# A change to a kernel

A Trainium2 kernel in raw Bass. Each change is traced through the code before it is run; then its result is given, and at the end why.

## The inputs

From the reference program:

~~~python
D_MODEL = 1024
BATCH = 1
SEQ = 1024
DEPTH = 1
DEC_BATCH = 8
DEC_SEQ = 16
PAST_LEN = 256
CHUNK = 64
EPS = 1e-6
SSM_HEADS = 32
SSM_HEADDIM = 64
D_INNER = SSM_HEADS * SSM_HEADDIM
D_STATE = 128
SSM_GROUPS = 8
HEADS_PER_GROUP = SSM_HEADS // SSM_GROUPS
CONV_W = 4
CONV_DIM = D_INNER + 2 * SSM_GROUPS * D_STATE
GROUP_NORM_DIM = D_INNER // SSM_GROUPS
N_HEADS = 16
N_KV = 4
HEAD_DIM = 64
Q_PER_KV = N_HEADS // N_KV
WINDOW = 128
WIN_CHUNKS = WINDOW // CHUNK
ATTN_DIM = N_HEADS * HEAD_DIM
KV_DIM = N_KV * HEAD_DIM
ATTN_SCALE = HEAD_DIM ** -0.5
PEER_HEADS = 8
N_KEYS = 128
N_EXPERTS = N_KEYS * N_KEYS
PEER_TOPK = 16
D_KEY = 256
D_HALF = D_KEY // 2
PEER_BLOCK = 256
OFF_XBC = D_INNER
OFF_DT = OFF_XBC + CONV_DIM
OFF_Q = OFF_DT + SSM_HEADS
OFF_K = OFF_Q + ATTN_DIM
OFF_V = OFF_K + KV_DIM
OFF_GATE = OFF_V + KV_DIM
IN_DIM = OFF_GATE + 2 * D_MODEL
kernel_name = "hybrid_ssd_swa_peer_stream_step"
~~~

The reference program's inputs, by name, type and shape:

~~~text
x_prompt: float32 [1, 1024, 1024]
x_sample: float32 [8, 16, 1024]
cache_attn_k: float32 [1, 8, 128, 4, 64]
cache_attn_v: float32 [1, 8, 128, 4, 64]
state_conv: float32 [1, 8, 3, 4096]
state_ssm: float32 [1, 8, 32, 64, 128]
c_prompt: float32 [1, 1024]
c_sample: float32 [8, 1024]
ada_w: float32 [1, 1024, 6144]
ada_b: float32 [1, 6144]
norm1_g: float32 [1, 1024]
w_in: float32 [1, 1024, 9760]
conv_w: float32 [1, 4, 4096]
conv_b: float32 [1, 4096]
dt_bias: float32 [1, 32]
a_log: float32 [1, 32]
d_skip: float32 [1, 32]
ssm_norm_g: float32 [1, 2048]
attn_sinks: float32 [1, 16]
w_branch_ssm: float32 [1, 2048, 1024]
w_branch_attn: float32 [1, 1024, 1024]
w_out: float32 [1, 1024, 1024]
norm2_g: float32 [1, 1024]
peer_wq: float32 [1, 1024, 2048]
peer_keys: float32 [1, 8, 2, 128, 128]
peer_u: float32 [1, 16384, 1024]
peer_v: float32 [1, 16384, 1024]
final_g: float32 [1024]
~~~

## The kernel

This version passes the check below. Parts that the changes do not touch are left out, as marked.

~~~python
import concourse.bass as bass
from concourse import mybir
from contextlib import ExitStack
P = 128
D = 1024
KD = D // P
SEQ = 1024
NB, TS = 8, 16
T = SEQ + NB * TS
NT = T // P
HALF = P // 2
NC_ = 1 + NB
EPS = 1e-6
COLS = ((0, 512), (512, 512), (1024, 128))
TB = 1536
CW = T // 3
DT = 5
ST = NT - DT
TD = DT * P
HW = TD // 2
TG_ = T - TD
H, HD, N = 32, 64, 128
G, R = 8, 4
INNER, CONV = H * HD, H * HD + 2 * G * N
TAPS = 4
NKV, QH, DH = 4, 4, 64
ATTN, KV = NKV * QH * DH, NKV * DH
PAST, CHUNK, N_KEYS = 128, 64, 128
PH, TOPK = 8, 16
HK = PH * TOPK
MZ, MG, MQ, MK, MX = INNER // P, 2 * D // P, ATTN // P, KV // P, CONV // P
TZ, TG, TQ = 0, MZ, MZ + MG
TK = TQ + MQ
NPLAIN = TK + MK
# ... lines 35 to 41 left out
ds = bass.ds
START = 1
C_ID, C_ONE, C_TRI, C_STRI, C_NEG, C_AM, C_IOTA, C_BM = 0, 128, 256, 512, 768, 1024, 1280, 1408
# ... lines 45 to 47 left out
    def __init__(self, eng, sem, per_turn=0, turn=0, before=0):
        self.eng, self.sem, self.per_turn, self.turn = eng, sem, per_turn, turn
        self.before = self.n = before
# ... lines 51 to 60 left out
def open_(nc, ctx):
# ... lines 62 to 67 left out
    def sb(name, shape, dt=F32):
        return ctx.enter_context(nc.sbuf_tensor(name, shape, dt))
    def pb(name, shape):
        return ctx.enter_context(nc.psum_tensor(name, shape, F32))
    def sem(name, n=None, at=START):
        got = [nc.alloc_semaphore(name if n is None else f"{name}{i}") for i in range(n or 1)]
        held.extend(got)
        for s in got:
            if at:
                nc.gpsimd.sem_inc(s, at)
        return got[0] if n is None else got
# ... lines 79 to 82 left out
def phase_modulation(nc, io, per):
    M = 2 * KD
    MB = 4
    with ExitStack() as ctx:
        sb, pb, sem = open_(nc, ctx)
        c = sb("cond", [P, KD, NC_])
        cs, bias, g1 = per["cond"], per["ada_b"], per["norm_g"]
        w = sb("ada_ring", [P, 2, MB, KD, P])
        raw = sb("mod_raw", [P, M, NC_])
        ps = pb("mod_psum", [P, 2, 512])
        consts_in, small_in, c_silu = sem("mod_consts_in"), sem("mod_small_in"), sem("mod_c_silu")
        w_in, mm, copied = sem("mod_w_in", 2), sem("mod_mm", 2), sem("mod_copied", 2)
# ... lines 95 to 136 left out
    for which, at in ((0, KD), (1, 4 * KD)):
# ... lines 138 to 181 left out
def phase_norm1(nc, io, per, hi, lo):
    with ExitStack() as ctx:
        sb, pb, sem = open_(nc, ctx)
        x = sb("n1_x", [P, KD, T])
        sq, tmp, rstd, out = sb("n1_sq", [P, 2, T]), sb("n1_tmp", [P, 2, T]), sb("n1_rstd", [P, T]), sb("n1_out", [P, 2, T])
        ps = pb("n1_ps", [P, TB])
        x_in = sem("n1_x_in")
# ... lines 189 to 203 left out
SPLIT = ((0, 0), (0, 1), (1, 0))
def product3(nc, ps, w, x, kt):
    for k in range(kt):
        for a, b in SPLIT:
            for c in range(3):
                last = nc.tensor.matmul(ps[:, c, 0:CW], w[a][:, k], x[b][:, k, c * CW:(c + 1) * CW],
                                        start=(k == 0 and (a, b) == SPLIT[0]), stop=(k == kt - 1 and (a, b) == SPLIT[-1]))
# ... lines 211 to 218 stand in the diff
        sb, pb, sem = open_(nc, ctx)
        w = sb("pr_w", [P, 2, KD, P])
        w2 = [sb("pr_w_" + n, [P, 2, KD, P], F32R) for n in ("hi", "lo")]
        wvd2 = [sb("pr_wvd_" + n, [P, KD, KV + H], F32R) for n in ("hi", "lo")]
        o = sb("pr_out", [P, 2, T])
        raw = sb("pr_raw", [P, 2, PADP + NB * PADS])
# ... lines 225 to 234 left out
        wm, mod_raw = sb("pr_wmod", [P, 2, KD, P]), sb("pr_mod_raw", [P, MODS, NC_])
        wm_in, mod_mm, mod_r, mod_added = sem("pr_wmod_in", 2), sem("pr_mod_mm", 2), sem("pr_mod_r", 2), sem("pr_mod_added")
        pm = pv[:, :, KV + H:KV + H + NC_]
        small_in, wvd_in = sem("pr_small_in"), sem("pr_wvd_in")
        w_hi, w_lo, wvd_hi, wvd_lo = sem("pr_w_hi", 2), sem("pr_w_lo", 2), sem("pr_wvd_hi"), sem("pr_wvd_lo")
        w_in, mm = sem("pr_w_in", 2), sem("pr_mm", 2)
        evac, stored = sem("pr_evac", 2), sem("pr_stored", 2)
# ... lines 242 to 246 left out
        @block.sync
        def _(sp):
# ... lines 249 to 265 stand in the diff
            sp.dma_start(io["v_sample"][:], vd[:, NT - 1, 0:KV]).then_inc(vstored, 16)
            for s in range(2):
                sp.wait_ge(tail_done[s], XT + START)
# ... lines 269 to 273 left out
        def _(pe):
            pe.wait_ge(wvd_lo, 1 + START)
            for t in range(NT):
                if t >= 2:
                    pe.wait_ge(vcopied, t - 1 + START)
                for k in range(KD):
                    for a, b in SPLIT:
                        last = nc.tensor.matmul(pv[:, t % 2, 0:KV + H], h[a][:, k, t * P:(t + 1) * P], wvd2[b][:, k],
                                                start=(k == 0 and (a, b) == SPLIT[0]), stop=(k == KD - 1 and (a, b) == SPLIT[-1]))
                last.then_inc(vmm, 1)
            def tile(i, s):
                pe.wait_ge(w_lo[s], i + 1 + START)
# ... lines 286 to 300 stand in the diff
            act.wait_ge(w_in[s], i * 16 + 16 + START)
            act.wait_ge(mm[s], i + START)
            nc.scalar.copy(w2[0][:, s], w[:, s]).then_inc(w_hi[s], 1)
        def rest_of_weights(dve, i, s):
            dve.wait_ge(w_hi[s], i + 1 + START)
            nc.vector.tensor_tensor(w2[1][:, s], w[:, s], w2[0][:, s].bitcast(F32), ALU.subtract).then_inc(w_lo[s], 1)
        @block.scalar
        def _(act):
            act.wait_ge(wvd_in, 16 + START)
# ... lines 310 to 316 stand in the diff
                        act.wait_ge(mm[s], i + 1 + START)
                        act.wait_ge(stored[s], i * 16 + START)
# ... lines 319 to 325 stand in the diff
                nc.scalar.copy(cut(raw[:, s, TAPS - 1:TAPS - 1 + 2 * CW]), ps[:, s, 0:2, 0:CW])
                nc.scalar.copy(raw[:, s, TAPS - 1 + 2 * CW:PADP], ps[:, s, 2, 0:SEQ - 2 * CW])
                nc.scalar.copy(raw[:, s, PADP:].rearrange("p (b t) -> p b t", t=PADS)[:, :, TAPS - 1:],
                               ps[:, s, 2, SEQ - 2 * CW:CW].rearrange("p (b t) -> p b t", t=TS)).then_inc(evac[s], 1)
                if more:
                    round_weights(act, i + (turns + 1), s)
            def give_xbc(i, s):
                act.wait_ge(conv_ready[s], i + 1 + START)
                act.wait_ge(stored[s], (i + turns) * 16 + START)
                nc.scalar.activation(o[:, s], acc2[:, s], ACT.Silu).then_inc(silu_done[s], 1)
                act.wait_ge(silu_done[s], i + 1 + START)
                act.dma_start(scr["xbc"][ds(i * 2 + s, 1)].rearrange("m p t -> p (m t)"), o[:, s]).then_inc(stored[s], 16)
# ... lines 338 to 349 left out
            for s in range(2):
                act.wait_ge(stored[s], (turns + XT) * 16 + START)
        @block.vector
        def _(dve):
            dve.wait_ge(wvd_hi, 1 + START)
            nc.vector.tensor_tensor(wvd2[1][:], wvd[:], wvd2[0][:].bitcast(F32), ALU.subtract).then_inc(wvd_lo, 1)
            for s in range(2):
                rest_of_weights(dve, 0, s)
            for t in range(NT):
                dve.wait_ge(vmm, t + 1 + START)
# ... lines 360 to 371 stand in the diff
                dve.wait_ge(mod_r[s], MODS // 2 + START)
            finish_modulation(nc, dve, per, mod_raw, MOD, MOD + MODS, mod_added)
            def convolve(i, more):
                ch = Steps(dve, chains, 12, i, before=1)
                for s in range(2):
                    if more:
                        rest_of_weights(dve, i + (turns + 1), s)
                    rp, rs = raw[:, s, 0:PADP], raw[:, s, PADP:].rearrange("p (b t) -> p b t", t=PADS)
                    dve.wait_ge(evac[s], i + turns + 1 + START)
# ... lines 381 to 404 left out
def phase_decay(nc, io, per, scr, vec):
    NP8 = NT - 1
    with ExitStack() as ctx:
        sb, pb, sem = open_(nc, ctx)
# ... lines 409 to 415 left out
        tri = [per["const"][:, C_TRI + n * P:C_TRI + (n + 1) * P] for n in range(2)]
# ... lines 417 to 440 left out
        def _(act):
            act.wait_ge(loaded, 32 + START)
            nc.scalar.activation(rate[:], rows[:, 1], ACT.Exp).then_inc(exped, 1)
            act.wait_ge(chain, 3 + START)
            nc.scalar.activation(t2[:], t1[:], ACT.Exp).then_inc(exped, 1)
# ... lines 446 to 448 left out
            nc.scalar.activation(toend[:], ps[:, 1, 0:NT * H].rearrange("p (t h) -> p t h", t=NT), ACT.Exp).then_inc(ended, 1)
        @block.tensor
        def _(pe):
            pe.wait_ge(chain, 6 + START)
            for b, (m, x) in enumerate(((tri, na), (stri, a))):
# ... lines 454 to 485 stand in the diff
        xdt_r, bk_r, seg_r, ea_r, dec_r, mt_r, cts_r = (sem("sd_" + n, 2) for n in ("xdtr", "bkr", "segr", "ear", "decr", "mtr", "ctsr"))
        y_r, s_r, y_read, h_done = (sem("sd_" + n, 2) for n in ("yr", "sr", "yread", "hdone"))
        xeb_r, sb_r, sb_done = (sem("sd_" + n, 2) for n in ("xebr", "sbr", "sbdone"))
        sq_r, var_r, root_r = (sem("sd_" + n) for n in ("sqr", "varr", "rootr"))
        y_out, y_st, hs_st, hp_st = sem("sd_yout", 2), sem("sd_yst", 2), sem("sd_hsst"), sem("sd_hpst")
        yg_r = sem("sd_yg")
# ... lines 492 to 494 left out
        tri = [per["const"][:, C_TRI + n * P:C_TRI + (n + 1) * P] for n in range(2)]
# ... lines 496 to 499 left out
        def previous(i, s, c):
            k = s * NT + c - 1
            return k % 2, i * (CH // 2) + k // 2 + 1
        SEMS_OF = (NB // 2, NB // 2 - 1)
        def sample_states_done(eng, i, s):
            q, u, _, _ = chunk(s, LAST)
            for e in range(2):
# ... lines 507 to 512 stand in the diff
            with eng.Fori(1, G // 2) as i:
                group(i, 0, (i - 1, 1))
                group(i, 1, (i, 0))
        @block.sync
        def _(sp):
            sp.dma_start(skip[:], io["d_skip"][:]).then_inc(small, 16)
            sp.dma_start(gain[:], io["ssm_g"][:]).then_inc(small, 16)
            with sp.Fori(0, G // 2) as i:
                for s in range(2):
                    g = i * 2 + s
                    sp.wait_ge(y_out[s], i + START)
# ... lines 524 to 534 stand in the diff
            def prepare(i, s, c):
# ... lines 536 to 542 stand in the diff
                pe.wait_ge(mt_r[q], u + START)
                for j in range(2):
# ... lines 545 to 555 stand in the diff
                pe.wait_ge(mt_r[q], u + 1 + START)
                pe.wait_ge(xdt_r[q], u + 1 + START)
                pe.wait_ge(cts_r[q], u + 1 + START)
                pe.wait_ge(y_read[q], u + START)
                pe.wait_ge(h_done[q], u + START)
                if c == LAST:
                    pe.wait_ge(h_in, i * 32 + (s + 1) * 16 + START)
                elif c > 0:
                    pq, n = previous(i, s, c)
                    pe.wait_ge(h_done[pq], n + START)
                for r in range(R):
# ... lines 567 to 573 left out
                    last = mm(o, xdt[:, q, r * HD:(r + 1) * HD], mt[:, q, r], start=(c == 0), stop=True, skip_group_check=(c == LAST))
                last.then_inc(y_r[q], 1)
                pe.wait_ge(bk_r[q], u + 1 + START)
                if c < LAST:
                    mm(psY[:, q, 256:512], bk[:, q], xe[:, q], start=True, stop=True).then_inc(s_r[q], 1)
                    return
                for b in range(NB):
# ... lines 581 to 598 stand in the diff
            def group(i, s, before):
                prepare(i, s, 0)
# ... lines 601 to 624 stand in the diff
                    act.wait_ge(tr[q], u + 1 + START)
                    act.wait_ge(s_r[q], u + START)
                    act.wait_ge(xdt_r[q], u + 1 + START)
                    nc.scalar.copy(bk[:, q], psT[:, q, 2 * P:3 * P]).then_inc(bk_r[q], 1)
                    act.wait_ge(cum[q], u + 1 + START)
# ... lines 630 to 653 stand in the diff
            act.wait_ge(hp_st, G * 16 + START)
        @block.gpsimd
        def _(pool):
            with pool.Fori(0, G // 2) as i:
                for s in range(2):
                    for c in range(NT):
                        q, u, ms, at = chunk(s, c)
                        u = i * (CH // 2) + u
# ... lines 662 to 668 stand in the diff
            v = nc.vector
            PER = 2 * (2 + (LAST - 1) + NB + 1)
# ... lines 671 to 689 stand in the diff
                    u = i * (CH // 2) + u
                    scaled = lambda out, kind: v.tensor_tensor(
# ... lines 692 to 698 stand in the diff
                    scaled(xdt, 2)
                    scaled(xe, 3).then_inc(xdt_r[q], 1)
                def masked(c):
                    q, u, ms, at = chunk(s, c)
# ... lines 703 to 705 left out
                    dve.wait_ge(y_r[q], u + START)
                    v.tensor_tensor(mt[:, q], dec[:, q], psT[:, q, 3 * P:4 * P].unsqueeze(1).to_broadcast([P, R, P]), ALU.mult).then_inc(mt_r[q], 1)
                def after(c):
                    q, u, ms, at = chunk(s, c)
                    u = i * (CH // 2) + u
                    dve.wait_ge(y_r[q], u + 1 + START)
# ... lines 712 to 720 left out
                    elif c < LAST:
                        hv = hp[:].rearrange("p (r d) -> p r d", d=HD)
                        pq, n = previous(i, s, c)
                        dve.wait_ge(h_done[pq], n + START)
                        ch.link(v.tensor_tensor(hv, hv, ea[:, q, :, P - 1:P].to_broadcast([P, R, HD]), ALU.mult))
                        v.tensor_tensor(hp[:], hp[:], psY[:, q, 256:512], ALU.add).then_inc(h_done[q], 1)
                    else:
                        dve.wait_ge(xdt_r[q], u + 1 + START)
                        dve.wait_ge(h_in, g * 16 + 16 + START)
                        def rows_of(b):
                            e, n = b % 2, b // 2
                            dve.wait_ge(sb_r[e], g * SEMS_OF[e] + n + START)
                            v.tensor_scalar(xeb[:, e], xe[:, q], per["const"][:, C_BM + b:C_BM + b + 1], None, ALU.mult).then_inc(xeb_r[e], 1)
                        def update(b):
                            e, n = b % 2, b // 2
                            hv = h0[:, b].rearrange("p (r d) -> p r d", d=HD)
                            ch.link(v.tensor_tensor(hv, hv, ea[:, q, :, b * TS + TS - 1:(b + 1) * TS].to_broadcast([P, R, HD]), ALU.mult))
                            if b < NB - 1:
# ... lines 739 to 745 stand in the diff
                                rows_of(b + 1)
                            update(b)
                before(0)
                masked(0)
                for c in range(NT):
# ... lines 751 to 763 stand in the diff
            ch.close()
            with dve.Fori(1, G // 2) as i:
                ch = Steps(dve, chain, PER, i, before=-1)
# ... lines 767 to 770 left out
def phase_attention(nc, io, per, scr):
    SCALE = DH ** -0.5
    LAST = NT - 1
    K2 = 2 * P
    with ExitStack() as ctx:
        sb, pb, sem = open_(nc, ctx)
# ... lines 777 to 821 left out
        def _(pe):
            mm = nc.tensor.matmul
            def scores(i, s, c):
# ... lines 825 to 829 left out
                if c < LAST:
                    lo = P if c == 0 else 0
                    for r in range(QH):
                        last = mm(psS[:, q, r, lo:K2], qT[:, s, r, c * P:(c + 1) * P], kT[:, s, (c - 1) * P + lo:(c + 1) * P], start=True, stop=True)
                else:
                    pe.wait_ge(qs_r[s], i + 1 + START)
                    for b in range(NB):
                        at = slice(SEQ + b * TS, SEQ + (b + 1) * TS)
# ... lines 838 to 974 left out
def phase_split_product(nc, io, per, name, src, weights, kt, extras, scale, dst):
    with ExitStack() as ctx:
        sb, pb, sem = open_(nc, ctx)
        x = [sb(f"{name}_x_{n}", [P, kt, T], F32R) for n in ("hi", "lo")]
        w = [sb(f"{name}_w_{n}", [P, 2, kt, P], F32R) for n in ("hi", "lo")]
        w_new = sb(f"{name}_w_new", [P, kt, P])
        ex = sb(f"{name}_extras", [P, len(extras), T])
        out = sb(f"{name}_out", [P, 2, T])
        g1 = sb(f"{name}_gate", [P, 2, NC_])
        ps = pb(f"{name}_ps", [P, 2, 3, 512])
# ... lines 985 to 990 stand in the diff
        block = begin(nc, ctx)
        @block.sync
        def _(sp):
            def load_weights(i, s):
                sp.wait_ge(w_lo[1 - s], i + s + START)
                sp.dma_start(w_new[:], weights[ds(i * 2 + s, 1)].rearrange("m p k c -> p (m k) c")).then_inc(w_in[s], 16)
            def load_extras(i, s):
                sp.wait_ge(done[1 - s], i + s + START)
                for n, tile in enumerate(extras):
                    sp.dma_start(ex[:, n], tile(i * 2 + s)).then_inc(ex_in[s], 16)
            load_weights(0, 0)
            for k in range(kt):
                if k >= 2:
                    sp.wait_ge(x_lo, k - 1 + START)
                sp.dma_start(out[:, k % 2], src[k]).then_inc(x_in[k % 2], 16)
# ... lines 1006 to 1013 left out
        def _(act):
            def high_weights(i, s):
# ... lines 1016 to 1021 stand in the diff
            high_weights(0, 0)
            for k in range(kt):
                act.wait_ge(x_in[k % 2], k // 2 * 16 + 16 + START)
                nc.scalar.copy(x[0][:, k], out[:, k % 2]).then_inc(x_hi, 1)
# ... lines 1026 to 1034 stand in the diff
        @block.tensor
        def _(pe):
            for k in range(kt):
# ... lines 1038 to 1054 left out
        def _(dve):
            v = nc.vector
            def low_weights(i, s):
                dve.wait_ge(w_hi[s], i + 1 + START)
                v.tensor_tensor(w[1][:, s], w_new[:], w[0][:, s].bitcast(F32), ALU.subtract).then_inc(w_lo[s], 1)
            def finish(i, s):
                m = i * 2 + s
                if scale == "modulation":
                    v.tensor_copy(g1[:, s], per["mod"][:, ds(m + 2 * KD, 1)].rearrange("p m c -> p (m c)")).then_inc(gate_r[s], 1)
# ... lines 1064 to 1069 stand in the diff
                    v.tensor_scalar(out[:, s, 2 * CW:SEQ], ps[:, s, 2, 0:SEQ - 2 * CW], g1[:, s, 0:1], None, ALU.mult)
                    v.tensor_tensor(samples(out[:, s]), ps[:, s, 2, SEQ - 2 * CW:CW].rearrange("p (b t) -> p b t", t=TS),
                                    g1[:, s, 1:NC_].unsqueeze(2).to_broadcast([P, NB, TS]), ALU.mult).then_inc(scaled[s], 1)
                else:
                    v.tensor_tensor(cut(out[:, s]), banks(ps[:, s]), cut(ex[:, 0]), ALU.mult).then_inc(scaled[s], 1)
                if adds:
                    dve.wait_ge(scaled[s], i + 1 + START)
                    v.tensor_tensor(out[:, s], out[:, s], ex[:, len(extras) - 1], ALU.add).then_inc(done[s], 1)
            low_weights(0, 0)
            for k in range(kt):
                dve.wait_ge(x_hi, k + 1 + START)
                v.tensor_tensor(x[1][:, k], out[:, k % 2], x[0][:, k].bitcast(F32), ALU.subtract).then_inc(x_lo, 1)
# ... lines 1082 to 1088 left out
def phase_merge(nc, io, per, scr):
    tile_of = lambda array, first: lambda m: array[ds(m + first, 1)].rearrange("m p t -> p (m t)")
    phase_split_product(nc, io, per, "ms", scr["ynorm"], io["w_ssm"], INNER // P, [tile_of(scr["plain"], TG)], "gate", scr["branch"])
# ... lines 1092 to 1095 left out
def phase_peer(nc, io, per, scr):
    with ExitStack() as ctx:
        per = dict(per, late=ctx.enter_context(nc.sbuf_tensor("late_const", [P, L_N], F32)))
        hd = [ctx.enter_context(nc.sbuf_tensor("hd_" + n, [P, KD, TD], F32R)) for n in ("hi", "lo")]
        rows = ctx.enter_context(nc.sbuf_tensor("h_rows", [P, ST, D], F32))
        at = ctx.enter_context(nc.sbuf_tensor("picked_at", [P, ST, HK], U32))
# ... lines 1102 to 1110 left out
def phase_norm2(nc, io, per, scr, hd, hg, rows):
    with ExitStack() as ctx:
        sb, pb, sem = open_(nc, ctx)
        x = sb("n2_x", [P, KD, T])
        sq, tmp, rstd, out = sb("n2_sq", [P, 2, T]), sb("n2_tmp", [P, 2, T]), sb("n2_rstd", [P, T]), sb("n2_out", [P, 2, T])
        ps, pst = pb("n2_ps", [P, TB]), pb("n2_pst", [P, 2, ST, P])
        late_in, x_in, squared, summed, rooted, chain, made, turned, kept = (
# ... lines 1118 to 1195 left out
        sb, pb, sem = open_(nc, ctx)
# ... lines 1197 to 1212 left out
        k_in, w_hi, w_lo, mm, q_r, sc_mm, sc_r, done = (sem("pk_" + n, HALVES) for n in ("kin", "whi", "wlo", "mm", "qr", "scmm", "scr", "done"))
        chain, e_in, e_out, out_r, w_in = (sem("pk_" + n) for n in ("chain", "ein", "eout", "outr", "win"))
# ... lines 1215 to 1219 left out
        def tile_of(n, s, k):
            return (n * 2 + s) * TURNS + k, k % RING, (n * 2 + s) * (TURNS // RING) + k // RING
# ... lines 1222 to 1435 left out
    S = 4
    US, UP = NBAT // S, NBAT // 2
    with ExitStack() as ctx:
        sb, pb, sem = open_(nc, ctx)
# ... lines 1440 to 1443 left out
        cur_r, stored, ev = sem("gt_cur_r", 2), sem("gt_stored", 2), sem("gt_ev", 2)
        hot_r, weighed, weighed_too, mm = (sem("gt_" + n, S) for n in ("hot", "weighed", "weighed_too", "mm"))
# ... lines 1446 to 1517 left out
def phase_experts(nc, io, per, scr, hd, rows, at, share):
# ... lines 1519 to 1526 left out
    GE = GB * E
    with ExitStack() as ctx:
        sb, pb, sem = open_(nc, ctx)
# ... lines 1530 to 1820 left out
def finish_output(nc, io, per, scr, acc, acc_g):
    LP = SEQ - TD
    with ExitStack() as ctx:
        sb, pb, sem = open_(nc, ctx)
        x = sb("fo_x", [P, KD, T])
        fg = sb("fo_g", [P, KD])
        sq, rstd, y = sb("fo_sq", [P, 2, T]), sb("fo_rstd", [P, T]), sb("fo_y", [P, 2, T])
        late = sb("fo_late", [P, 2, P])
        ps, pst = pb("fo_ps", [P, TB]), pb("fo_pst", [P, 2, ST * P])
        x_in, x_r, y_st, y_r = sem("fo_xin"), sem("fo_xr"), sem("fo_yst", 2), sem("fo_yr")
# ... lines 1831 to 1890 left out
def build(nc, io, outs):
    io = dict(io, **outs)
    with ExitStack() as ctx:
        sb, pb, sem = open_(nc, ctx)
        dram = lambda name, shape: nc.dram_tensor(name, shape, F32, kind="Internal").ap()
        scr = {
            "plain": dram("scr_plain", [NPLAIN, P, T]), "xbc": dram("scr_xbc", [MX, P, T]),
            "vd": dram("scr_vd", [P, NT, KV + H]), "ynorm": dram("scr_ynorm", [INNER // P, P, T]),
            "attn": dram("scr_attn", [ATTN // P, P, T]), "merged": dram("scr_merged", [KD, P, T]), "branch": dram("scr_branch", [KD, P, T]),
            "x1": dram("scr_x1", [KD, P, T]), "gate": dram("scr_gate", [P, TD // HALF, N_KEYS, HALF]), "u_rows": dram("scr_u_rows", [N_KEYS * P, D]),
        }
        per = {"mod": sb("mod", [P, 6 * KD, NC_]),
               "gain": sb("gain", [P, 2, KD, NC_]), "eps": sb("eps", [P, 1]),
               "cond": sb("cond_silu", [P, KD, NC_]), "ada_b": sb("ada_bias", [P, 6 * KD]), "norm_g": sb("norm_gains", [P, 2, KD])}
        nc.vector.memset(per["eps"][:], EPS)
        with nc.sbuf_tensor("const", [P, C_N], F32) as const:
            front = dict(per, const=const)
            phase_modulation(nc, io, front)
# ... lines 1909 to 1915 stand in the diff
        phase_peer(nc, io, per, scr)
def kernel(**inputs):
# ... lines 1918 to 1941 left out
    w_in = a["w_in"][0]
# ... lines 1943 to 1951 left out
        "ada_w": tiles(a["ada_w"][0]), "ada_b": col(a["ada_b"][0], 6 * KD),
        "norm_g": np.stack([col(a["norm1_g"][0], KD), col(a["norm2_g"][0], KD)], 1),
        "final_g": col(a["final_g"], KD),
        "w_main": tiles(np.concatenate([cols(0, INNER), cols(off_g, 2 * D), cols(off_q, ATTN), cols(off_k, KV), cols(off_xbc, CONV)], 1)),
# ... lines 1956 to 1978 left out
    feed, io = {}, {}
    for name, v in arrays.items():
        feed["in_" + name] = np.ascontiguousarray(v)
        io[name] = nc.dram_tensor("in_" + name, feed["in_" + name].shape, F32, kind="ExternalInput").ap()
# ... lines 1983 to 1998 left out
~~~

## The check

Each version is built for the chip and then run in the instruction-level simulator with its race detector on. The run must end, and the outputs must be finite and agree with the reference within bounds. A version can fail by a data race, a semaphore race, a deadlock, NaN or inf, wrong values, a read of memory that it has not written, or a refusal by the build. The simulator fills memory that was never written with NaN and refuses most reads of bytes that still belong to an earlier tile.

## Change 1, to the kernel above

~~~diff
--- before.py
+++ after.py
@@ -211,8 +211,9 @@
     return last
 def phase_projection(nc, io, per, h, scr):
     MOD, MODS = 2 * KD, 4 * KD
-    runs = ((TZ, MZ, ACT.Silu), (TG, MG, ACT.Sigmoid), (TQ, MQ + MK, ACT.Copy))
-    turns = NPLAIN // 2
+    runs = ((0, MZ, ACT.Silu, 0), (MZ, MQ + MK, ACT.Copy, MG))
+    turns = (MZ + MQ + MK) // 2
+    ZT = MZ // 2
     XT = MX // 2
     PADP, PADS = TAPS - 1 + SEQ, TAPS - 1 + TS
     with ExitStack() as ctx:
@@ -249,17 +250,18 @@
             sp.dma_start(wvd[:], io["w_vdt"][:]).then_inc(wvd_in, 16)
             sp.dma_start(hist[:], io["conv_hist"][:]).then_inc(small_in, 16)
             sp.dma_start(cw[:], io["conv_w"][:]).then_inc(small_in, 16)
-            def load(i, s):
+            def load(i, s, skipped):
                 sp.wait_ge(w_lo[s], i + START)
-                sp.dma_start(w[:, s], io["w_main"][ds(i * 2 + s, 1)].rearrange("m p k c -> p (m k) c")).then_inc(w_in[s], 16)
-            with sp.Fori(0, MODS // 2) as i:
+                sp.dma_start(w[:, s], io["w_main"][ds(i * 2 + s + skipped, 1)].rearrange("m p k c -> p (m k) c")).then_inc(w_in[s], 16)
+            with sp.Fori(0, ZT) as i:
                 for s in range(2):
-                    load(i, s)
-                    sp.wait_ge(mod_mm[s], i + START)
-                    sp.dma_start(wm[:, s], io["ada_w"][ds(i * 2 + s + MOD, 1)].rearrange("m p k c -> p (m k) c")).then_inc(wm_in[s], 16)
-            with sp.Fori(MODS // 2, turns + XT) as i:
+                    load(i, s, 0)
+                    for r in range(2):
+                        sp.wait_ge(mod_mm[r], i * 2 + s + START)
+                        sp.dma_start(wm[:, r], io["ada_w"][ds(i * 4 + (s * 2 + r + MOD), 1)].rearrange("m p k c -> p (m k) c")).then_inc(wm_in[r], 16)
+            with sp.Fori(ZT, turns + XT) as i:
                 for s in range(2):
-                    load(i, s)
+                    load(i, s, MG)
             sp.wait_ge(vcopied, NT + START)
             sp.dma_start(scr["vd"][:], vd[:]).then_inc(vstored, 16)
             sp.dma_start(io["v_prompt"][:], vd[:, NT - 2, 0:KV]).then_inc(vstored, 16)
@@ -286,15 +288,16 @@
                 pe.wait_ge(evac[s], i + START)
                 product3(nc, ps[:, s], [x[:, s] for x in w2], h, KD).then_inc(mm[s], 1)
             pe.wait_ge(vcopied, NT + START)
-            with pe.Fori(0, MODS // 2) as i:
+            with pe.Fori(0, ZT) as i:
                 for s in range(2):
                     tile(i, s)
-                    pe.wait_ge(wm_in[s], i * 16 + 16 + START)
-                    pe.wait_ge(mod_r[s], i + START)
-                    for k in range(KD):
-                        last = nc.tensor.matmul(pm[:, s], wm[:, s, k], per["cond"][:, k], start=(k == 0), stop=(k == KD - 1))
-                    last.then_inc(mod_mm[s], 1)
-            with pe.Fori(MODS // 2, turns + XT) as i:
+                    for r in range(2):
+                        pe.wait_ge(wm_in[r], (i * 2 + s) * 16 + 16 + START)
+                        pe.wait_ge(mod_r[r], i * 2 + s + START)
+                        for k in range(KD):
+                            last = nc.tensor.matmul(pm[:, r], wm[:, r, k], per["cond"][:, k], start=(k == 0), stop=(k == KD - 1))
+                        last.then_inc(mod_mm[r], 1)
+            with pe.Fori(ZT, turns + XT) as i:
                 for s in range(2):
                     tile(i, s)
         def round_weights(act, i, s):
@@ -310,7 +313,7 @@
             nc.scalar.copy(wvd2[0][:], wvd[:]).then_inc(wvd_hi, 1)
             for s in range(2):
                 round_weights(act, 0, s)
-            for first, count, func in runs:
+            for first, count, func, skipped in runs:
                 f = first // 2
                 with act.Fori(f, f + count // 2) as i:
                     for s in range(2):
@@ -319,7 +322,7 @@
                         nc.scalar.activation(cut(o[:, s]), banks(ps[:, s]), func).then_inc(evac[s], 1)
                         round_weights(act, i + 1, s)
                         act.wait_ge(evac[s], i + 1 + START)
-                        act.dma_start(scr["plain"][ds(i * 2 + s, 1)].rearrange("m p t -> p (m t)"), o[:, s]).then_inc(stored[s], 16)
+                        act.dma_start(scr["plain"][ds(i * 2 + s + skipped, 1)].rearrange("m p t -> p (m t)"), o[:, s]).then_inc(stored[s], 16)
             def take_raw(i, s, more):
                 act.wait_ge(mm[s], i + turns + 1 + START)
                 act.wait_ge(tail_done[s], i + START)
@@ -360,12 +363,13 @@
                 nc.vector.tensor_copy(vd[:, t], pv[:, t % 2, 0:KV + H]).then_inc(vcopied, 1)
             Steps(dve, chains).step(nc.vector.memset(raw[:, :, 0:TAPS - 1], 0.0))
             dve.wait_ge(small_in, 32 + START)
-            with dve.Fori(1, MODS // 2 + 1) as i:
+            with dve.Fori(1, ZT + 1) as i:
                 for s in range(2):
                     rest_of_weights(dve, i, s)
-                    dve.wait_ge(mod_mm[s], i + START)
-                    nc.vector.tensor_copy(mod_raw[:, ds(i * 2 + (s - 2), 1)].rearrange("p m c -> p (m c)"), pm[:, s]).then_inc(mod_r[s], 1)
-            with dve.Fori(MODS // 2 + 1, turns + 1) as i:
+                    for r in range(2):
+                        dve.wait_ge(mod_mm[r], i * 2 + (s - 1) + START)
+                        nc.vector.tensor_copy(mod_raw[:, ds(i * 4 + (s * 2 + r - 4), 1)].rearrange("p m c -> p (m c)"), pm[:, r]).then_inc(mod_r[r], 1)
+            with dve.Fori(ZT + 1, turns + 1) as i:
                 for s in range(2):
                     rest_of_weights(dve, i, s)
             for s in range(2):
@@ -454,32 +458,44 @@
                 nc.tensor.matmul(ps[:, b, 0:NP8 * H], m[0], x[:, 0:NP8].rearrange("p t h -> p (t h)"), start=True, stop=True)
                 last = nc.tensor.matmul(ps[:, b, NP8 * H:NT * H], m[1], x[:, NP8], start=True, stop=True)
             last.then_inc(summed, 1)
-def phase_ssd(nc, io, per, scr):
+def phase_ssd(nc, io, per, scr, h):
     with ExitStack() as ctx0:
         vec = ctx0.enter_context(nc.sbuf_tensor("decay_vec", [P, G, 4, NT, R], F32))
         phase_decay(nc, io, per, scr, vec)
-        ssd_groups(nc, io, per, scr, vec)
-def ssd_groups(nc, io, per, scr, vec):
+        ssd_groups(nc, io, per, scr, vec, h)
+def ssd_groups(nc, io, per, scr, vec, h):
     LAST = NT - 1
     CH = 18
     W = R * HD
+    VCOLS = [(a, min(W, T - a)) for a in range(0, T, W)]
+    NV = len(VCOLS)
+    FP = KD * len(SPLIT)
+    PIECES = T // CW
+    F = FP * PIECES
     with ExitStack() as ctx:
         sb, pb, sem = open_(nc, ctx)
-        xT, bT, cT, zT = sb("sd_xT", [P, 2, 2, T]), sb("sd_bT", [P, 2, T]), sb("sd_cT", [P, 2, T]), sb("sd_zT", [P, 2, 2, T])
+        xT, bT, cT, zT = sb("sd_xT", [P, 2, 2, T]), sb("sd_bT", [P, 2, T]), sb("sd_cT", [P, 2, T]), sb("sd_zT", [P, 2, T])
         h0 = sb("sd_h0", [P, NB, W])
         hp = sb("sd_h", [P, W])
         vg = sb("sd_vec", [P, 2, 4, NT, R])
         skip, gain = sb("sd_skip", [P, G, 2]), sb("sd_gain", [P, G, 2])
         sg = sb("sd_skip_gain", [P, 2, 2, 2])
-        y, sq, rs = sb("sd_y", [P, 2, 2, T]), sb("sd_sq", [P, 2, T]), sb("sd_rs", [P, T])
+        y, rs = sb("sd_y", [P, 2, 2, T]), sb("sd_rs", [P, T])
+        sq = zT
         xdt, xe, bk = sb("sd_xdt", [P, 2, W]), sb("sd_xe", [P, 2, W]), sb("sd_bk", [P, 2, N])
-        seg, dec, ea, mt, cts = (sb("sd_" + n, [P, 2, R, P]) for n in ("seg", "dec", "ea", "mt", "cts"))
+        seg, ea, cts = (sb("sd_" + n, [P, 2, R, P]) for n in ("seg", "ea", "cts"))
+        dec = mt = seg
         xeb = sb("sd_xeb", [P, 2, W])
         psT = pb("sd_psT", [P, 2, 512])
-        psA = pb("sd_psA", [P, 2, 512])
+        psA = pb("sd_psA", [P, 512])
         psY = pb("sd_psY", [P, 2, 512])
-        psR = pb("sd_psR", [P, 2, 512])
-        x_in, h_in = sem("sd_in", 2), sem("sd_h_in")
+        psR = pb("sd_psR", [P, 2, W])
+        psF = pb("sd_psF", [P, 2, 512])
+        fw, fw2 = sb("sd_gate_w", [P, KD, P]), [sb("sd_gate_w_" + n, [P, 2, KD, P], F32R) for n in ("hi", "lo")]
+        fo = sb("sd_gate_out", [P, 2, CW])
+        fw_in, fw_hi, fw_lo = sem("sd_fw_in"), sem("sd_fw_hi", 2), sem("sd_fw_lo", 2)
+        f_mm, f_out, f_st = sem("sd_f_mm", 2), sem("sd_f_out", 2), sem("sd_f_st", 2)
+        x_in, z_in, h_in = sem("sd_in", 2), sem("sd_z_in"), sem("sd_h_in")
         small = sem("sd_small")
         vg_ready = sem("sd_vg", 2)
         tr, cum = sem("sd_tr", 2), sem("sd_cum", 2)
@@ -507,6 +523,12 @@
                 eng.wait_ge(sb_done[e], (i * 2 + s + 1) * SEMS_OF[e] + START)
             eng.wait_ge(h_done[q], i * (CH // 2) + u + 1 + START)
         FINAL = (G // 2 - 1, 1)
+        VARIANCES = {0: (0, 2), 3: (2, 4), 4: (4, NV)}
+        ROOTS = {2: (0, 2), 4: (2, 4), 5: (4, NV)}
+        TAKEN = {4: 0, 7: 1}
+        IN_CHUNK = 9
+        IN_CHUNKS = IN_CHUNK * (LAST - 1)
+        IN_ROWS = (2 * F - IN_CHUNKS) // NB
         def over_groups(eng, group):
             group(0, 0, None)
             group(0, 1, (0, 0))
@@ -524,11 +546,17 @@
                     tile_of = lambda src, m: src[ds(m, 1)].rearrange("m p t -> p (m t)")
                     for j in range(2):
                         sp.dma_start(xT[:, s, j], tile_of(scr["xbc"], g * 2 + j)).then_inc(x_in[s], 16)
-                        sp.dma_start(zT[:, s, j], tile_of(scr["plain"], g * 2 + (TZ + j))).then_inc(x_in[s], 16)
                     sp.dma_start(bT[:, s], tile_of(scr["xbc"], g + INNER // P)).then_inc(x_in[s], 16)
                     sp.dma_start(cT[:, s], tile_of(scr["xbc"], g + (INNER // P + G))).then_inc(x_in[s], 16)
+                    sp.wait_ge(fw_lo[1], g + START)
+                    sp.dma_start(fw[:], io["w_main"][ds(g * 2 + TG, 1)].rearrange("m p k c -> p (m k) c")).then_inc(fw_in, 16)
                     sp.wait_ge(hs_st, g * 16 + START)
                     sp.dma_start(h0[:], io["ssm_in"][ds(g, 1)].rearrange("g n b w -> n (g b) w")).then_inc(h_in, 16)
+                    sp.wait_ge(fw_lo[0], g + 1 + START)
+                    sp.dma_start(fw[:], io["w_main"][ds(g * 2 + (TG + 1), 1)].rearrange("m p k c -> p (m k) c")).then_inc(fw_in, 16)
+                    sp.wait_ge(var_r, g * NV + START)
+                    for j in range(2):
+                        sp.dma_start(zT[:, j], tile_of(scr["plain"], g * 2 + (TZ + j))).then_inc(z_in, 16)
         @block.tensor
         def _(pe):
             mm = nc.tensor.matmul
@@ -536,7 +564,7 @@
                 q, u, ms, at = chunk(s, c)
                 u = i * (CH // 2) + u
                 if c == 0:
-                    pe.wait_ge(x_in[s], i * 96 + 96 + START)
+                    pe.wait_ge(x_in[s], i * 64 + 64 + START)
                     pe.wait_ge(vg_ready[s], i + 1 + START)
                 pe.wait_ge(xdt_r[q], u + START)
                 pe.wait_ge(bk_r[q], u + START)
@@ -545,11 +573,25 @@
                     nc.tensor.transpose(psT[:, q, j * P:(j + 1) * P], xT[:, s, j, at], ident)
                 nc.tensor.transpose(psT[:, q, 2 * P:3 * P], bT[:, s, at], ident)
                 mm(psT[:, q, 3 * P:4 * P], bT[:, s, at], cT[:, s, at], start=True, stop=True).then_inc(tr[q], 1)
-                pe.wait_ge(seg_r[q], u + START)
-                pe.wait_ge(ea_r[q], u + START)
+                pq, n = previous(i, s, c)
+                pe.wait_ge(seg_r[pq], n + START)
+                pe.wait_ge(ea_r[pq], n + START)
                 for r in range(R):
-                    last = mm(psA[:, q, r * P:(r + 1) * P], vg[:, s, 0, c, r:r + 1].to_broadcast([P, P]), tri[ms], start=True, stop=True)
+                    last = mm(psA[:, r * P:(r + 1) * P], vg[:, s, 0, c, r:r + 1].to_broadcast([P, P]), tri[ms], start=True, stop=True)
                 last.then_inc(cum[q], 1)
+            def gates(i, s, first, end):
+                g = i * 2 + s
+                for f in range(first, end):
+                    n, p = f // FP, f % FP
+                    j, k, (a, b) = n // PIECES, p // len(SPLIT), SPLIT[p % len(SPLIT)]
+                    at = slice(n % PIECES * CW, (n % PIECES + 1) * CW)
+                    if f % F == 0:
+                        pe.wait_ge(fw_lo[j], g + 1 + START)
+                    if p == 0:
+                        pe.wait_ge(f_out[n % 2], g * PIECES + n // 2 + START)
+                    last = mm(psF[:, n % 2, 0:CW], fw2[a][:, j, k], h[b][:, k, at], start=(p == 0), stop=(p == FP - 1))
+                    if p == FP - 1:
+                        last.then_inc(f_mm[n % 2], 1)
             def scan(i, s, c):
                 q, u, ms, at = chunk(s, c)
                 u = i * (CH // 2) + u
@@ -581,18 +623,19 @@
                     e, n = b % 2, b // 2
                     pe.wait_ge(xeb_r[e], i * NB + s * (NB // 2) + n + 1 + START)
                     if n == 0:
-                        pe.wait_ge(root_r, i * 6 + s * 3 + START)
+                        pe.wait_ge(root_r, (i * 2 + s) * NV + START)
                     pe.wait_ge(sb_done[e], (i * 2 + s) * SEMS_OF[e] + n + START)
-                    last = mm(psR[:, e, 0:W], bk[:, q], xeb[:, e], start=True, stop=True)
+                    last = mm(psR[:, e], bk[:, q], xeb[:, e], start=True, stop=True)
                     last.then_inc(s_r[q] if b == NB - 1 else sb_r[e], 1)
+                    gates(i, s, IN_CHUNKS + b * IN_ROWS, IN_CHUNKS + (b + 1) * IN_ROWS if b < NB - 1 else 2 * F)
             def variances(i, s, first, end):
                 if first == 0:
                     pe.wait_ge(sq_r, i * 2 + s + 1 + START)
                     sample_states_done(pe, i, s)
                 for n in range(first, end):
-                    a, w = COLS[n]
-                    if n == 2:
-                        pe.wait_ge(root_r, i * 6 + s * 3 + 1 + START)
+                    a, w = VCOLS[n]
+                    if n >= 2:
+                        pe.wait_ge(root_r, (i * 2 + s) * NV + n - 1 + START)
                     for j in range(2):
                         last = mm(psR[:, n % 2, 0:w], ones, sq[:, j, a:a + w], start=(j == 0), stop=(j == 1))
                     last.then_inc(var_r, 1)
@@ -601,24 +644,41 @@
                 for c in range(NT):
                     if c < LAST:
                         prepare(i, s, c + 1)
+                        if c > 0:
+                            gates(i, s, (c - 1) * IN_CHUNK, c * IN_CHUNK)
                     scan(i, s, c)
-                    if before and c == 0:
-                        variances(*before, 0, 2)
-                    if before and c == 2:
-                        variances(*before, 2, 3)
+                    if before and c in VARIANCES:
+                        variances(*before, *VARIANCES[c])
             over_groups(pe, group)
-            variances(*FINAL, 0, 3)
+            variances(*FINAL, 0, NV)
         @block.scalar
         def _(act):
-            def roots(i, s):
-                act.wait_ge(y_out[1 - s], i + s + START)
-                for n, (a, w) in enumerate(COLS):
-                    act.wait_ge(var_r, i * 6 + s * 3 + n + 1 + START)
+            def roots(i, s, first, end):
+                if first == 0:
+                    act.wait_ge(y_out[1 - s], i + s + START)
+                for n in range(first, end):
+                    a, w = VCOLS[n]
+                    act.wait_ge(var_r, (i * 2 + s) * NV + n + 1 + START)
                     nc.scalar.activation(rs[:, a:a + w], psR[:, n % 2, 0:w], ACT.Sqrt, bias=per["eps"][:, 0:1], scale=1.0 / W).then_inc(root_r, 1)
+            def round_gate_weights(i, s, j, first):
+                g = i * 2 + s
+                act.wait_ge(fw_in, g * 32 + j * 16 + 16 + START)
+                if not first:
+                    act.wait_ge(f_mm[j], g * PIECES - (1 - j) + START)
+                nc.scalar.copy(fw2[0][:, j], fw[:]).then_inc(fw_hi[j], 1)
+            def take_gates(i, s, n):
+                g, b = i * 2 + s, n % 2
+                act.wait_ge(f_mm[b], g * PIECES + n // 2 + 1 + START)
+                act.wait_ge(f_st[b], (g * PIECES + n // 2) * 16 + START)
+                nc.scalar.copy(fo[:, b], psF[:, b, 0:CW]).then_inc(f_out[b], 1)
+                act.wait_ge(f_out[b], g * PIECES + n // 2 + 1 + START)
+                m, at = n // PIECES, slice(n % PIECES * CW, (n % PIECES + 1) * CW)
+                act.dma_start(scr["plain"][ds(g * 2 + (TG + m), 1), :, at].rearrange("m p t -> p (m t)"), fo[:, b]).then_inc(f_st[b], 16)
             def store_y(i, s):
                 act.wait_ge(y_out[s], i + 1 + START)
                 act.dma_start(scr["ynorm"][ds((i * 2 + s) * 2, 2)].rearrange("m p t -> p m t"), y[:, s]).then_inc(y_st[s], 16)
             def group(i, s, before):
+                round_gate_weights(i, s, 0, before is None)
                 for c in range(NT):
                     q, u, ms, at = chunk(s, c)
                     u = i * (CH // 2) + u
@@ -630,24 +690,31 @@
                     act.wait_ge(cts_r[q], u + START)
                     act.wait_ge(h_done[q], u + START)
                     act.wait_ge(seg_r[q], u + 1 + START)
-                    nc.scalar.activation(ea[:, q].rearrange("p r l -> p (r l)"), psA[:, q], ACT.Exp).then_inc(ea_r[q], 1)
+                    nc.scalar.activation(ea[:, q].rearrange("p r l -> p (r l)"), psA[:], ACT.Exp).then_inc(ea_r[q], 1)
                     act.wait_ge(mt_r[q], u + START)
                     for r in range(R):
                         last = nc.scalar.activation(dec[:, q, r], seg[:, q, r], ACT.Exp, bias=vg[:, s, 1, c, r:r + 1])
                     last.then_inc(dec_r[q], 1)
-                    if before and c == 2:
-                        roots(*before)
-                    if before and c == 5:
+                    if c == 2:
+                        round_gate_weights(i, s, 1, before is None)
+                    if before and c in ROOTS:
+                        roots(*before, *ROOTS[c])
+                    if c in TAKEN:
+                        take_gates(i, s, TAKEN[c])
+                    if before and c == 7:
                         store_y(*before)
+                for n in range(len(TAKEN), 2 * PIECES):
+                    take_gates(i, s, n)
                 act.wait_ge(yg_r, i * 2 + s + 1 + START)
-                act.wait_ge(var_r, i * 6 + s * 3 + START)
                 nc.scalar.activation(sq[:], y[:, s], ACT.Square).then_inc(sq_r, 1)
                 sample_states_done(act, i, s)
                 act.dma_start(io["ssm_sample"][ds(i * 2 + s, 1)].rearrange("g n b w -> n (g b) w"), h0[:]).then_inc(hs_st, 16)
                 act.dma_start(io["ssm_prompt"][ds(i * 2 + s, 1)].rearrange("g n w -> n (g w)"), hp[:]).then_inc(hp_st, 16)
             over_groups(act, group)
-            roots(*FINAL)
+            roots(*FINAL, 0, NV)
             store_y(*FINAL)
+            for b in range(2):
+                act.wait_ge(f_st[b], G * PIECES * 16 + START)
             for s in range(2):
                 act.wait_ge(y_st[s], G // 2 * 16 + START)
             act.wait_ge(hs_st, G * 16 + START)
@@ -662,7 +729,7 @@
                         pool.wait_ge(ea_r[q], u + 1 + START)
                         pool.wait_ge(y_r[q], u + START)
                         if c == 0:
-                            pool.wait_ge(x_in[s], i * 96 + 96 + START)
+                            pool.wait_ge(x_in[s], i * 64 + 64 + START)
                         nc.gpsimd.tensor_tensor(cts[:, q], cT[:, s, at].unsqueeze(1).to_broadcast([P, R, P]), ea[:, q], ALU.mult).then_inc(cts_r[q], 1)
         @block.vector
         def _(dve):
@@ -671,19 +738,22 @@
             dve.wait_ge(small, 32 + START)
             def normalize(ch, i, s):
                 g = i * 2 + s
-                dve.wait_ge(root_r, g * 3 + 3 + START)
+                dve.wait_ge(root_r, g * NV + NV + START)
                 ch.link(v.reciprocal(rs[:], rs[:]))
                 dve.wait_ge(yg_r, g + 1 + START)
                 for j in range(2):
                     ins = v.scalar_tensor_tensor(out=y[:, s, j], in0=y[:, s, j], scalar=sg[:, s, 1, j:j + 1], in1=rs[:], op0=ALU.mult, op1=ALU.mult)
                 ins.then_inc(y_out[s], 1)
+            def rest_of_gate_weights(g, j):
+                dve.wait_ge(fw_hi[j], g + 1 + START)
+                v.tensor_tensor(fw2[1][:, j], fw[:], fw2[0][:, j].bitcast(F32), ALU.subtract).then_inc(fw_lo[j], 1)
             def group(ch, i, s, last):
                 g = i * 2 + s
                 v.tensor_copy(vg[:, s].rearrange("p k t r -> p (k t r)"), vec[:, ds(g, 1)].rearrange("p g k t r -> p (g k t r)")).then_inc(vg_ready[s], 1)
                 ch.link(v.tensor_copy(sg[:, s, 0], skip[:, ds(g, 1)].rearrange("p g j -> p (g j)")))
                 ch.link(v.tensor_copy(sg[:, s, 1], gain[:, ds(g, 1)].rearrange("p g j -> p (g j)")))
                 dve.wait_ge(vg_ready[s], i + 1 + START)
-                dve.wait_ge(x_in[s], i * 96 + 96 + START)
+                dve.wait_ge(x_in[s], i * 64 + 64 + START)
                 dve.wait_ge(y_st[s], i * 16 + START)
                 def before(c):
                     q, u, ms, at = chunk(s, c)
@@ -692,7 +762,8 @@
                         out[:, q].rearrange("p (r d) -> p r d", d=HD), psT[:, q, 0:W].rearrange("p (r d) -> p r d", d=HD),
                         vg[:, s, kind, c].unsqueeze(2).to_broadcast([P, R, HD]), ALU.mult)
                     dve.wait_ge(cum[q], u + 1 + START)
-                    v.tensor_tensor(seg[:, q], psA[:, q].rearrange("p (r l) -> p r l", r=R),
+                    dve.wait_ge(y_r[q], u + START)
+                    v.tensor_tensor(seg[:, q], psA[:].rearrange("p (r l) -> p r l", r=R),
                                     neg[ms].unsqueeze(1).to_broadcast([P, R, P]), ALU.add).then_inc(seg_r[q], 1)
                     dve.wait_ge(tr[q], u + 1 + START)
                     dve.wait_ge(s_r[q], u + START)
@@ -739,7 +810,7 @@
                                 dve.wait_ge(sb_r[e], g * SEMS_OF[e] + n + 1 + START)
                             else:
                                 dve.wait_ge(s_r[q], u + 1 + START)
-                            v.tensor_tensor(h0[:, b], h0[:, b], psR[:, e, 0:W], ALU.add).then_inc(h_done[q] if b == NB - 1 else sb_done[e], 1)
+                            v.tensor_tensor(h0[:, b], h0[:, b], psR[:, e], ALU.add).then_inc(h_done[q] if b == NB - 1 else sb_done[e], 1)
                         rows_of(0)
                         for b in range(NB):
                             if b < NB - 1:
@@ -751,13 +822,18 @@
                     if c < LAST:
                         before(c + 1)
                     after(c)
-                    if last and c == 3:
+                    if last and c == 6:
                         normalize(ch, *last)
                     if c < LAST:
                         masked(c + 1)
+                    if c == 0:
+                        rest_of_gate_weights(g, 0)
+                    if c == 4:
+                        rest_of_gate_weights(g, 1)
                 q, u, _, _ = chunk(s, LAST)
                 dve.wait_ge(y_read[q], i * (CH // 2) + u + 1 + START)
-                v.tensor_tensor(y[:, s], y[:, s], zT[:, s], ALU.mult).then_inc(yg_r, 1)
+                dve.wait_ge(z_in, g * 32 + 32 + START)
+                v.tensor_tensor(y[:, s], y[:, s], zT[:], ALU.mult).then_inc(yg_r, 1)
             ch = Steps(dve, chain, PER - 1, 0)
             group(ch, 0, 0, None)
             group(ch, 0, 1, (0, 0))
@@ -985,6 +1061,7 @@
         x_in, x_hi, x_lo = sem(f"{name}_x_in", 2), sem(f"{name}_x_hi"), sem(f"{name}_x_lo")
         w_in, w_hi, w_lo, mm, ex_in, scaled, done, stored, gate_r = (
             sem(f"{name}_{n}", 2) for n in ("w_in", "w_hi", "w_lo", "mm", "ex_in", "scaled", "done", "stored", "gate_r"))
+        opened = sem(f"{name}_opened", 2)
         adds = scale == "modulation" or len(extras) > 1
         if not adds:
             done = scaled
@@ -1016,6 +1093,10 @@
                 act.wait_ge(w_in[s], i * 16 + 16 + START)
                 act.wait_ge(mm[s], i + START)
                 nc.scalar.copy(w[0][:, s], w_new[:]).then_inc(w_hi[s], 1)
+            def open_gate(i, s):
+                if scale == "gate":
+                    act.wait_ge(ex_in[s], (i + 1) * 16 * len(extras) + START)
+                    nc.scalar.activation(ex[:, 0], ex[:, 0], ACT.Sigmoid).then_inc(opened[s], 1)
             def store(i, s):
                 act.wait_ge(done[s], i + 1 + START)
                 act.dma_start(dst[ds(i * 2 + s, 1)].rearrange("m p t -> p (m t)"), out[:, s]).then_inc(stored[s], 16)
@@ -1026,9 +1107,11 @@
             high_weights(0, 1)
             with act.Fori(0, KD // 2 - 1) as i:
                 for s in range(2):
+                    open_gate(i, s)
                     high_weights(i + 1, s)
                     store(i, s)
             for s in range(2):
+                open_gate(KD // 2 - 1, s)
                 store(KD // 2 - 1, s)
             for s in range(2):
                 act.wait_ge(stored[s], KD // 2 * 16 + START)
@@ -1064,6 +1147,8 @@
                     dve.wait_ge(gate_r[s], i + 1 + START)
                 dve.wait_ge(stored[s], i * 16 + START)
                 dve.wait_ge(ex_in[s], (i + 1) * 16 * len(extras) + START)
+                if scale == "gate":
+                    dve.wait_ge(opened[s], i + 1 + START)
                 dve.wait_ge(mm[s], i + 1 + START)
                 if scale == "modulation":
                     v.tensor_scalar(cut(out[:, s, 0:2 * CW]), ps[:, s, 0:2, 0:CW], g1[:, s, 0:1], None, ALU.mult)
@@ -1909,7 +1994,7 @@
             with nc.sbuf_tensor("h_hi", [P, KD, T], F32R) as hi, nc.sbuf_tensor("h_lo", [P, KD, T], F32R) as lo:
                 phase_norm1(nc, io, front, hi, lo)
                 phase_projection(nc, io, front, (hi, lo), scr)
-            phase_ssd(nc, io, front, scr)
+                phase_ssd(nc, io, front, scr, (hi, lo))
             phase_attention(nc, io, front, scr)
             phase_merge(nc, io, front, scr)
             phase_out(nc, io, front, scr)
~~~

### Trace

1. Hunks in order.
- Projection: `runs`, `turns` (21 to 13), `ZT`=8, and tile indices with `skipped`. Four modulation tiles per trip now use `wm`, `pm`, `mod_mm`, `mod_r`.
- `phase_ssd` receives `h`. `zT` is halved, `sq = zT`, `dec = mt = seg`. `psA` is one bank, `psR` is `[P, 2, W]`, and `psF` is new. New names are `fw`, `fw2`, `fo` and the `fw_*`, `f_*`, `z_in` semaphores.
- SP: `x_in` has four loads, and the `fw` and z loads are new.
- PE: `prepare` waits on the previous chunk; `gates` is new; variances come in five pieces.
- ACT: split roots, gate weight rounding, gate evacuation.
- Pool: the `x_in` count.
- DVE: low gate weights, later `normalize`, z wait.
- Split product: `opened` and a Sigmoid in place on `ex[:, 0]`.
- Build: h stays open over `phase_ssd`.

2. Projection indices. MZ=16, MG=16, MQ=8, MK=2, so turns=13. Trips 0..7 load tiles 0..15. Trip 8 loads 8*2+16=32, the first Q tile. Trip 13 loads 42=NPLAIN, the first XBC tile. Stores shift by the same 16.
Modulation: `i * 4 + (s * 2 + r + MOD)` covers 32 tiles at i=0..7. DVE's first trip i=1 waits `mod_mm[r]` for 1 at s=0 and 2 at s=1, and writes tiles 0..3. The last, i=8, writes 28..31. Each `mod_r[r]` ends at 16=MODS//2.

3. Projection deadlock? PE at (0, s=1) needs `mod_r[r]`=1, which follows `rest_of_weights(1,0)`, hence `w_hi[0]`=2 and SP's `load(1,0)`. SP first issues the s=1 `wm` loads, which need `mod_mm[r]`=1, supplied by PE at (0,0). The chain moves.

4. Space, in bytes per partition.
- h: 73728. `vec`: 4608. Permanent tiles: 1728+576+4+288+192+64=2852.
- Const through C_BM plus 8 columns: 5664; C_N itself is left out.
- ssd: xT 18432, bT+cT+zT 27648, h0 8192, hp 1024, vg 1152, skip/gain/sg 160, y 18432, rs 4608, xdt+xe+bk 5120, seg+ea+cts 12288, xeb 2048, fw 4096, fw2 16384, fo 3072; sum 122656.
- Total 209508 against about 212,800. It fits by about 3,300, subject to C_N, padding and the hidden lines.
PSUM: psT 2, psA 1, psY 2, psR 2*256*4=2048 bytes, so 1, psF 2. That is exactly 8 banks.

5. `dec = mt = seg`. Can DVE overwrite mt while PE reads it? `dve.wait_ge(y_r[q], u + START)` now stands before the seg write, and PE's y product carries `y_r`. ACT turns seg into dec after `seg_r`, and DVE multiplies in place. `masked` has waits in left-out lines; the passing version already needed dec complete there.
Single `psA`: chunk c+1 waits `seg_r[pq]` and `ea_r[pq]` for chunk c. At s=0, c=0, k=-1 gives pq=1, n=9i, the last chunk of the previous trip. Both readers are covered.

6. z and sq share memory. z for group g loads after `var_r` reaches 5g, so all earlier variance matmuls have read sq. DVE waits `z_in` for 32g+32 before multiplying; ACT writes sq after `yg_r`. That ordering also replaces the removed `var_r` wait. `x_in` becomes 4*16=64 at all readers.

7. Gate weights. F=72, 144 matmuls per group. Chunks 1..7 take 9 each, 63 in total; rows 0..6 take 10 each and row 7 takes 133..143, so 63+70+11=144. Rounding j=0 for group g waits `f_mm[0]` for 3g-1. Piece n=2, the last with j=0, is the second increment of the previous group. For j=1 the value is 3g, piece n=5. SP reloads `fw` after `fw_lo[0]` or `fw_lo[1]`, so both readers have finished.

8. Gate progress. n=0 ends at f=23 in chunk 3, and ACT takes it at c=4. n=1 ends at f=47 in chunk 6 and is taken at c=7. n=2 starts at f=48 in chunk 6 needing only the c=4 evacuation. n=3 starts at f=72 in row 0 needing `fw_lo[1]` from DVE c=4 and `f_out[1]` from ACT c=7. Later pieces are taken after ACT's chunk loop, which does not need the sample rows. Nothing circular appears. `fo` is protected by `f_st`, and the final waits are 24*16 per slot.

9. Roots. All five arrive by ACT c=5, and `normalize` runs at c=6. PE's piece n>=2 waits `root_r` for n-1 in the group, which is the earlier user of the same half. That protects addresses. Does it protect the bank?

10. `psR` was `[P, 2, 512]`, two banks; now halves 0 and 1 share one bank. In `variances(*FINAL, 0, NV)`, PE writes half 0 for n=0 and increments `var_r`. For n=1 there is no `root_r` wait, so it writes half 1 at once. ACT, released by the first increment, runs `psR[:, n % 2, 0:w]` with Sqrt on half 0. No line orders that ACT read against PE's n=1 write. The same occurs for n=2 against the root of n=1: PE waits only for root 1, while ACT proceeds to half 1.
The Trainium skill's PSUM page says that two engines on one bank and 32-partition quadrant collide even at disjoint columns, and are not arbitrated. Here all 128 partitions are used.

11. The same question in the sample rows. DVE calls `rows_of(b + 1)` before `update(b)`. PE row 1 needs `xeb_r[1]` and `sb_done[1]`, neither of which follows DVE's read of `psR[:, 0]` in `update(0)`. Ten gate matmuls lie between rows 0 and 1 on PE; that is time, not an ordering. The first group already has this pair.
Does surrounding code keep engines off one bank? ACT waits `xdt_r[q], u + 1` before reading columns 256:384 of psT, though DVE reads only 0:256. It also waits `seg_r[q]` before reading psA. Those waits serve only bank separation.

12. Split product. ACT waits the full `ex_in` count, applies Sigmoid in place and increments `opened`; DVE waits `opened` before use. Reload waits on `done`. For extras(0,1), `done[0]`=1 needs `finish(0,0)`, whose `open_gate(0,0)` precedes it on ACT, and `high_weights(1,0)` precedes `open_gate(0,1)`. It closes, apart from the hidden SP order.

13. Weighing. Indices, counts, aliases and progress hold. The unordered pair is the shared `psR` bank: PE writes against DVE reads in the sample rows from the first group, and against ACT's root reads at the end, where timing separates nothing. It would surface as a PSUM bank conflict. The remaining doubt is whether the detector judges by bank order or only by bytes; by bytes, the halves are properly guarded. The forecast is a data race.

Verdict before the run: it fails with a data race (chance of passing: 36 in 100).

### Result

The version failed with a data race.

~~~text
PsumBankConflict: PSUM bank conflict (core 0): DVE READ(sd_psR) and the earlier PE WRITE(sd_psR) both use PSUM bank 5, partitions 0-31, and nothing orders them: the earlier instruction is PE instruction #5055 and engine DVE is only synchronized with PE instructions through #5044.
Prior Instruction I-2400 :  PE Matmult wait:S[sd_sbdone1]>=1 out=[dt.float32@sd_psR_set+256:[[512, 128], [1, 256]]] in=[dt.float32@sd_xeb_set+256:[[512, 128], [1, 256]], dt.float32@sd_bk_set:[[256, 128], [1, 128]]] start_tensor_calc=True stop_tensor_calc=True tile_size=(128, 128) tile_position=(0, 0)  update:S[sd_sbr1]++1
Current Instruction I-5338 : DVE TensorTensor wait:S[sd_sbr0]>=2 out=[dt.float32@sd_h0_set:[[2048, 128], [1, 256]]] in=[dt.float32@sd_h0_set:[[2048, 128], [1, 256]], dt.float32@sd_psR_set:[[512, 128], [1, 256]]] op=AluOpType.add  update:S[sd_sbdone0]++1
~~~

## Why change 1 failed

Another version passed the same check. Against the failing version (the hunks that bear on the fault; 5 others are left out):

~~~diff
--- before.py
+++ after.py
@@ -467,8 +467,7 @@
     LAST = NT - 1
     CH = 18
     W = R * HD
-    VCOLS = [(a, min(W, T - a)) for a in range(0, T, W)]
-    NV = len(VCOLS)
+    NV = len(COLS)
     FP = KD * len(SPLIT)
     PIECES = T // CW
     F = FP * PIECES
@@ -489,12 +488,12 @@
         psT = pb("sd_psT", [P, 2, 512])
         psA = pb("sd_psA", [P, 512])
         psY = pb("sd_psY", [P, 2, 512])
-        psR = pb("sd_psR", [P, 2, W])
-        psF = pb("sd_psF", [P, 2, 512])
+        psR = pb("sd_psR", [P, 2, 512])
+        psF = pb("sd_psF", [P, 512])
         fw, fw2 = sb("sd_gate_w", [P, KD, P]), [sb("sd_gate_w_" + n, [P, 2, KD, P], F32R) for n in ("hi", "lo")]
         fo = sb("sd_gate_out", [P, 2, CW])
         fw_in, fw_hi, fw_lo = sem("sd_fw_in"), sem("sd_fw_hi", 2), sem("sd_fw_lo", 2)
-        f_mm, f_out, f_st = sem("sd_f_mm", 2), sem("sd_f_out", 2), sem("sd_f_st", 2)
+        f_mm, f_out, f_st = sem("sd_f_mm"), sem("sd_f_out"), sem("sd_f_st", 2)
         x_in, z_in, h_in = sem("sd_in", 2), sem("sd_z_in"), sem("sd_h_in")
         small = sem("sd_small")
         vg_ready = sem("sd_vg", 2)
@@ -588,10 +587,10 @@
                     if f % F == 0:
                         pe.wait_ge(fw_lo[j], g + 1 + START)
                     if p == 0:
-                        pe.wait_ge(f_out[n % 2], g * PIECES + n // 2 + START)
-                    last = mm(psF[:, n % 2, 0:CW], fw2[a][:, j, k], h[b][:, k, at], start=(p == 0), stop=(p == FP - 1))
+                        pe.wait_ge(f_out, g * 2 * PIECES + n + START)
+                    last = mm(psF[:, 0:CW], fw2[a][:, j, k], h[b][:, k, at], start=(p == 0), stop=(p == FP - 1))
                     if p == FP - 1:
-                        last.then_inc(f_mm[n % 2], 1)
+                        last.then_inc(f_mm, 1)
             def scan(i, s, c):
                 q, u, ms, at = chunk(s, c)
                 u = i * (CH // 2) + u
@@ -625,7 +624,7 @@
                     if n == 0:
                         pe.wait_ge(root_r, (i * 2 + s) * NV + START)
                     pe.wait_ge(sb_done[e], (i * 2 + s) * SEMS_OF[e] + n + START)
-                    last = mm(psR[:, e], bk[:, q], xeb[:, e], start=True, stop=True)
+                    last = mm(psR[:, e, 0:W], bk[:, q], xeb[:, e], start=True, stop=True)
                     last.then_inc(s_r[q] if b == NB - 1 else sb_r[e], 1)
                     gates(i, s, IN_CHUNKS + b * IN_ROWS, IN_CHUNKS + (b + 1) * IN_ROWS if b < NB - 1 else 2 * F)
             def variances(i, s, first, end):
@@ -633,7 +632,7 @@
                     pe.wait_ge(sq_r, i * 2 + s + 1 + START)
                     sample_states_done(pe, i, s)
                 for n in range(first, end):
-                    a, w = VCOLS[n]
+                    a, w = COLS[n]
                     if n >= 2:
                         pe.wait_ge(root_r, (i * 2 + s) * NV + n - 1 + START)
                     for j in range(2):
@@ -810,7 +809,7 @@
                                 dve.wait_ge(sb_r[e], g * SEMS_OF[e] + n + 1 + START)
                             else:
                                 dve.wait_ge(s_r[q], u + 1 + START)
-                            v.tensor_tensor(h0[:, b], h0[:, b], psR[:, e], ALU.add).then_inc(h_done[q] if b == NB - 1 else sb_done[e], 1)
+                            v.tensor_tensor(h0[:, b], h0[:, b], psR[:, e, 0:W], ALU.add).then_inc(h_done[q] if b == NB - 1 else sb_done[e], 1)
                         rows_of(0)
                         for b in range(NB):
                             if b < NB - 1:
~~~

The change declares `psR = pb("sd_psR", [P, 2, W])`. Both halves take 2·256·4 = 2048 bytes, one PSUM bank.

DVE issues `rows_of(0)`, `rows_of(1)`, then `update(0)`, so `xeb_r[1]` can release PE's row 1 before DVE has read half 0. PE's `sb_done[e]` wait for row 1 is on `sb_done[1]` at START, already met. It guards half 1 only. DVE's add in `update(0)` waits `sb_r[0]` >= 2, row 0's matmul. That is PE #5044; ten gate matmuls follow, then row 1 at #5055. The two instructions touch different columns of bank 5 with no order between them.

The deciding rule is stated by the message and by the Trainium skill's PSUM page: different engines on one bank and quadrant must be ordered, whatever the columns.

The repair's `psR = pb("sd_psR", [P, 2, 512])` restores one bank per half, as the kernel before the change had. That cures the pair. The bank is paid for by `psF = pb("sd_psF", [P, 512])`, with PE waiting `f_out` for every earlier piece. The 512-wide pieces of `COLS` return too.

The results of a run on a chip could be harmed: the page reports PSUM_COLLISION with wrong read data when such accesses overlap. Whether these two overlap in time is not run.

The trace in hindsight. Step 11 decided it: it names the reported pair, row 1's matmul against `update(0)`, with ten gate matmuls between. Step 10 finds a second pair on the same bank, `variances` against `roots`. The passing version lacks it, since its halves lie in separate banks.

Step 11 is false twice. "DVE reads only 0:256" of psT: `masked` also reads `psT[:, q, 3 * P:4 * P]`, columns 384:512. "Those waits serve only bank separation": ACT's `seg_r[q]` wait also orders its read of `seg` for `dec`.

The result settles step 13's doubt: the detector judges by bank. It also shows that the build accepted step 4's space, which rested on the left-out C_N. Parts of steps 5 and 12 rested on left-out lines too.

To carry over. When a PSUM tile shrinks so that two alternating halves share one 2 KiB bank, check each engine's access to one half against the other engine's access to the other. Semaphores kept per half do not order that pair.
